# A change to a kernel

A Trainium2 kernel in raw Bass. Each change is traced through the code before it is run; then its result is given, and at the end why.

## The inputs

From the reference program:

~~~python
D_MODEL = 1024
BATCH = 1
SEQ = 128
DEPTH = 2
DEC_BATCH = 1
DEC_SEQ = 512
PAST_LEN = 128
GRID_W = 64
N_EVEN = (DEPTH + 1) // 2
N_ODD = DEPTH // 2
D_MIX = D_MODEL
D_A = D_MIX // 2
H_A = 4
DH_A = D_A // H_A
CHUNK = 128
D_RG = D_MIX // 2
H_RG = 8
BLK_RG = D_RG // H_RG
CONV_W = 4
RG_C = 8.0
HEAD_DIM = 64
N_HEADS = D_MIX // HEAD_DIM
N_KV = 4
GQA = N_HEADS // N_KV
WINDOW = 128
QBLK = 128
ROPE_BASE = 10000.0
D_FF = 4 * D_MODEL
N_MOD = 6
EPS = 1e-6
NEG_INF = -1e30
kernel_name = 'hybrid_dit_gmlp_rglru_swa_step'
~~~

The reference program's inputs, by name, type and shape:

~~~text
x_prompt: float32 [1, 128, 1024]
x_sample: float32 [1, 512, 1024]
c: float32 [1, 1024]
state_rglru: float32 [1, 1, 2, 512]
cache_k: float32 [1, 1, 128, 4, 64]
cache_v: float32 [1, 1, 128, 4, 64]
c_ctx: float32 [1024]
w_mod: float32 [2, 1024, 6144]
b_mod: float32 [2, 6144]
norm_mix_pre: float32 [2, 1024]
norm_mix_post: float32 [2, 1024]
norm_ffn_pre: float32 [2, 1024]
norm_ffn_post: float32 [2, 1024]
w_ffn_in: float32 [2, 1024, 4096]
w_ffn_out: float32 [2, 4096, 1024]
w_in_even: float32 [1, 1024, 2048]
w_out_even: float32 [1, 1024, 1024]
gmlp_norm: float32 [1, 512]
gmlp_ws: float32 [1, 4, 128, 128]
gmlp_bs: float32 [1, 4, 128]
rg_conv_w: float32 [1, 2, 4, 512]
rg_conv_b: float32 [1, 2, 512]
rg_wa: float32 [1, 2, 8, 64, 64]
rg_ba: float32 [1, 2, 512]
rg_wi: float32 [1, 2, 8, 64, 64]
rg_bi: float32 [1, 2, 512]
rg_lambda: float32 [1, 2, 512]
w_qkv: float32 [1, 1024, 1536]
w_out_odd: float32 [1, 1024, 1024]
attn_sink: float32 [1, 16]
~~~

## The kernel

This version passes the check below. Parts that the changes do not touch are left out, as marked.

~~~python
from contextlib import ExitStack
import numpy as np
import concourse.bass as bass
from concourse import mybir
P = 128
D = 1024
KD = D // P
TT = 5
TOK = TT * P
LAT = 4
FF = 4 * D
FC = FF // 512
HD = 64
NKV = 4
N_MOD = 6
RAWN = 2
RING = 6
AS = 6
EPS = 1e-6
G_MIX, G_FFN, CW, CB, BA, BI, LAM, ST, BS, NCOL = 0, 16, 32, 64, 72, 80, 88, 96, 104, 108
def schedule():
    loads, steps = [], []
    n = dict(block=0, a=0, b=0, m=0)
    def load(kind, **spec):
        blocks = 0 if kind == "mod" else 2
        loads.append(dict(kind=kind, first=n["block"], blocks=blocks, m=n["m"], **spec))
        n["block"] += blocks
        return len(loads) - 1
    def step(kind, uses_a=0, uses_b=0, uses_m=0, frees=0, **spec):
        s = dict(kind=kind, a=n["a"], b=n["b"], m=n["m"], split=[], **spec)
        n["a"] += uses_a
        n["b"] += uses_b
        n["m"] += uses_m
        if frees:
            done = n.setdefault("freed", 0)
            s["split"] = list(range(done + RING, done + RING + frees))
            n["freed"] = done + frees
        s["frees"] = frees
        steps.append(s)
        return s
    pend = []
    def flush():
        if pend:
            kind, layer, c, half, k = pend.pop()
            step(kind, uses_m=1, layer=layer, c=c, half=half, n=k)
    cb, nread, nvec = [0], [0], [0]
    def mod(layer, c, half):
        flush()
        ld = load("mod", layer=layer, c=c, half=half, kh=0, n=nread[0], vec=None)
        load("mod", layer=layer, c=c, half=half, kh=1, n=nread[0], vec=None)
        step("mod", uses_m=1, layer=layer, c=c, half=half, ld=ld, n=cb[0])
        pend.append(("modfin", layer, c, half, cb[0]))
        cb[0] += 1
        nread[0] += 1
    def vec_load(layer, c, half):
        v = nvec[0]
        nvec[0] += 1
        ld = load("mod", layer=layer, c=c, half=half, kh=0, n=None, vec=v)
        load("mod", layer=layer, c=c, half=half, kh=1, n=None, vec=v)
        return dict(v=v, ld=ld, half=(layer, c, half))
    def vec_sum(vec):
        flush()
        step("vsum", uses_m=1, v=vec["v"], n=cb[0])
        pend.append(("vfin", *vec["half"], cb[0]))
        cb[0] += 1
    def apair(what, tile, src, col, part=None, ld=None, norm=0, kh=0):
        if ld is None:
            ld = load("acols", src=src, col=col)
        j = loads[ld]["first"]
        if part == 0:
            return step("A", uses_a=0, what=what, tile=tile, j=j, parts=(0,), fin=False, norm=norm, kh=kh), ld
        return step("A", uses_a=2, frees=2, what=what, tile=tile, j=j, parts=(1,) if part == 1 else (0, 1), fin=True, norm=norm, kh=kh), ld
    def bgroup(what, nb, t, j, ph=None):
        step("B", uses_b=1, frees=4 if t == TT - 1 else 0, what=what, nb=nb, t=t, j=j, ph=ph)
    def bhalf(src, nb, kh):
        return loads[load("bcols", src=src, col=512 * nb, kh=kh)]["first"]
    def bload(src, nb):
        j = bhalf(src, nb, 0)
        bhalf(src, nb, 1)
        return j
    tcount = [0]
    def P_(ph, t, parts=("post", "pre")):
        for part in parts:
            if (part == "post" and ph) or (part == "pre" and ph < 4):
                step(part, ph=ph, t=t, yb=n["b"] - 1)
    def T_(ph, t, cut=True):
        step("T", uses_m=2, ph=ph, t=t, n=tcount[0])
        if cut:
            cut_()
    def cut_():
        of = next(s for s in reversed(steps) if s["kind"] == "T")
        step("cut", ph=of["ph"], t=of["t"], tm=of["m"], n=tcount[0])
        tcount[0] += 1
    def normed(ph, t):
        if t > 1:
            T_(ph, t - 2, cut=False)
        P_(ph, t, ("post",))
        if t > 1:
            cut_()
        P_(ph, t, ("pre",))
    def gate_out(layer, c, half):
        step("gout", q=gate_no(layer, c, half))
    def gate_in(layer, c, half):
        step("gin", q=gate_no(layer, c, half), layer=layer, c=c, half=half)
    def ffn(layer, fillers, late, ahead=None, vec=()):
        fill, vec = list(fillers), list(vec)
        ph = 1 if layer == 0 else 3
        def tiles(nt, part=None, ld=None):
            ld = apair("ffn", nt + 32 * layer, ("w1", layer), nt * P, part, ld, ph)[1]
            steps[-1]["by_rows"] = nt == 4 * FC - 2
            return ld
# ... lines 112 to 185 left out
    def rg(tile, d):
        step("rg", uses_a=2, tile=tile, d=d)
    def root(tile):
        step("root", tile=tile)
    fill = [(0, 2, 0), (0, 2, 1), (0, 3, 0), (0, 3, 1)]
    after = {("v", 0): [(rg, 0, 0)], ("v", 1): [(rg, 0, 1), (mod, *fill[0])], ("v", 2): [(root, 0)], ("v", 4): [(rg, 1, 0)],
             ("u", 0): [(rg, 1, 1), (step, "vroot"), (mod, *fill[1])], ("u", 1): [(root, 1)], ("u", 2): [(rg, 2, 0), (mod, *fill[2])],
             ("u", 3): [(rg, 2, 1)], ("u", 4): [(root, 2)]}
    for what, nb in (("v", 1), ("u", 0)):
# ... lines 195 to 225 left out
    for nb in (0, 1):
# ... lines 227 to 244 left out
    units = [(g, t) for t in range(TT) for g in range(NKV)]
    last = len(units) - 1
    def unit(kind, i, **uses):
        step(kind, n=i, g=units[i][0], t=units[i][1], **uses)
    def turn(i, kts):
        step("TR", n=i, g=units[i][0], t=units[i][1], kts=[kt for kt in kts if kt < len(key_tiles(units[i][1]))])
    def around(i):
        unit("S", i, heads=(0, 1))
        unit("max", i, heads=(0, 1))
        if i:
            unit("sums", i - 1)
        if i > 1 + NKV:
            turn(i - 2, (0, 1))
        if i > 2:
            unit("rest", i - 3)
        unit("S", i, heads=(2, 3))
        unit("exps", i, heads=(0, 1))
        if i < last:
            unit("Q", i + 1, uses_m=1)
        unit("max", i, heads=(2,))
        if i > 1:
            turn(i - 2, (2, 3) if i > 1 + NKV else (0,))
        unit("max", i, heads=(3,))
        if i < last:
            unit("queries", i + 1, u=n["m"] - 1)
        unit("exps", i, heads=(2, 3))
        if i > 1:
            unit("PV", i - 2, uses_m=1, alone=False)
    k_read = {}
    def keys_turned(t, group=None):
        k_read[t] = n["m"]
        step("kT", uses_m=1, t=t, group=group)
    for nb in (2, 0, 1):
        j = j_kv if nb == 2 else bload(("w_qkv",), nb)
        for t in range(TT):
# ... lines 280 to 295 left out
            if nb == 0 and t == 4:
                gate_out(1, 2, 1)
            step("rope", nb=nb, t=t, group=group, pu=k_read[t - 2] if nb == 2 and t > 2 else None)
            if nb == 1 and t == 1:
                unit("Q", 0, uses_m=1)
                unit("queries", 0, u=n["m"] - 1)
            if nb == 1 and t in (2, 3):
                around(t - 2)
        if nb == 2:
            step("kvout", group=group - t)
    for i in range(2, last + 1):
        around(i)
    def wout(nb, t, j, **spec):
        bgroup("wout", nb, t, j, ph=3)
        steps[-1].update(spec)
    j0 = bload(("w_out_odd",), 0)
    wout(0, 0, j0, pt=True)
    unit("sums", last)
    wout(0, 1, j0, pt=True)
    unit("rest", last - 2)
    for i in (last - 1, last):
        unit("PV", i, uses_m=1, alone=True)
        unit("rest", i)
    for nb in (0, 1):
        j = bload(("w_out_odd",), nb) if nb else j0
# ... lines 321 to 354 left out
def gate_no(layer, c, half):
    return 4 * layer + 2 * (c == 5) + half
def key_tiles(t):
    if t == 0:
        return [0]
    return sorted([TT] + list(range(max(1, t - 1), min(LAT, t + 1) + 1)), key=key_slot)
def key_slot(k):
    return {0: 0, 1: 1, 2: 2, TT: 3, 3: 4, 4: 5}[k]
def mask_start(t):
    return {0: P, 1: 2 * P, 4: 4 * P}.get(t, 0)
def pv_steps(n):
    return sum(len(key_tiles(t)) for t in range(TT) for _ in range(NKV) if t * NKV + _ < n)
def hybrid_step(nc, A):
    f32, f32r, bf16 = mybir.dt.float32, mybir.dt.float32r, mybir.dt.bfloat16
    ALU, ACT, AX = mybir.AluOpType, mybir.ActivationFunctionType, mybir.AxisListType
    LOADS, STEPS = schedule()
    ctx = ExitStack()
    with ctx:
        def sb(name, shape, dt=f32):
            return ctx.enter_context(nc.sbuf_tensor(name, shape, dt))
        def alias(name, shape, dt=f32):
            with nc.sbuf_tensor(name, shape, dt) as t:
                return t
        def sem(name):
            return ctx.enter_context(nc.semaphore(name))
        X = sb("X", [P, TT, D])
        EARLY_H = alias("EARLY_H", [P, 2 * KD * TOK])
        HH = sb("HH", [P, KD, TOK], f32r)
        HL = sb("HL", [P, KD, TOK], f32r)
        WHF = alias("WHF", [P, RING * 1024])
        WH = sb("WH", [P, RING, 1024], f32r)
        WL = sb("WL", [P, RING, 1024], f32r)
        RAW = sb("RAW", [P, RAWN, 2048])
        MX = alias("MX", [P, 2 * AS * TOK])
        MXR = alias("MXR", [P, 2 * AS * TOK], f32r)
        AH = sb("AH", [P, AS, TOK], f32r)
        AL = sb("AL", [P, AS, TOK], f32r)
        ACCR = alias("ACCR", [P, TT, D], f32r)
        ACC = sb("ACC", [P, TT, D])
        GG = sb("GG", [P, 4, D])
        QS = alias("QS", [P, 2, 512], f32r)
        HF = sb("HF", [P, KD, P])
        PART = sb("PART", [P, 512])
        Q2B = sb("Q2B", [P, 512])
        GC = sb("GC", [P, 8, 2, 4])
        GCB = sb("GCB", [P, 2, 2, 2, 4])
        GCN = sb("GCN", [P, 2, 2, 2, 4])
        IDN = sb("IDN", [P, P])
        CC = sb("CC", [P, 2, KD])
        CSG = sb("CSG", [P, 2, KD])
        CL = sb("CL", [P, KD, 32])
        MODC = sb("MODC", [P, 2, 4, KD, 2])
        PC = sb("PC", [P, NCOL])
        BC = sb("BC", [P, 2, N_MOD * KD])
        STAT = sb("STAT", [P, TT, 6])
        EPSC = sb("EPSC", [P, 1])
        LG = sb("LG", [P, 4, 8])
        NCL = sb("NCL", [P, 8])
        NS = sb("NS", [P, 8])
        SV = sb("SV", [P, TT, 3])
        AST = sb("AST", [P, 2, 6, 4])
        SINK = sb("SINK", [P, 16])
        NSINK = sb("NSINK", [P, 16])
        ONES = sb("ONES", [P, 32])
        PS = ctx.enter_context(nc.psum_tensor("PS", [P, 8, 512], f32))
        PSF = PS[:, :, :].rearrange("p b n -> p (b n)")
        U = ACC[:, :, 0:512]
        V = ACC[:, :, 512:1024]
        XR = MX[:, 0:2560].rearrange("p (j n) -> p j n", j=4)
        GT = MX[:, 2560:5120].rearrange("p (j n) -> p j n", j=4)
        BD = MX[:, 5120:7168].rearrange("p (w d j n) -> p w d j n", w=2, d=2, j=4)
        GMN = MX[:, 7168:7680]
        YBH, YBL = (MXR[:, c:c + 2560].rearrange("p (j n) -> p j n", j=4) for c in (0, 2560))
        YAH, YAL = ACCR[:, :, 512:1024], MXR[:, 5120:7680].rearrange("p (t n) -> p t n", t=TT)
        VSUM = [GG[:, 1 - i, :].rearrange("p (v n) -> p v n", v=2) for i in (0, 1)]
        GGF = GG[:, :, :].rearrange("p v n -> p (v n)")
        RG = [GGF[:, i * TOK:(i + 1) * TOK] for i in range(6)]
        RR, II, TH = RG[0:2], RG[2:4], RG[4:6]
        WST, WSR = HF[:, 0:4, :], HF[:, 4:8, :]
        SHEET, SHEET2 = HF[0:NCOL, 0, :], HF[0:2 * N_MOD * KD, 1, :]
        KH = AH[:, :, :].rearrange("p s n -> p (s n)")[:, 0:3072].rearrange("p (g n) -> p g n", g=NKV)
        KL = AL[:, :, :].rearrange("p s n -> p (s n)")[:, 0:3072].rearrange("p (g n) -> p g n", g=NKV)
        QK2 = GGF[:, 0:512]
        ROPE = GGF[:, 512:1024].rearrange("p (w t n) -> p w t n", w=2, t=LAT)
        KTOK = GGF[:, 1024:2048].rearrange("p (s n) -> p s n", s=4)
        Q2 = [PART[:, :], Q2B[:, :]]
        Z = GGF.rearrange("p (u h n) -> p u h n", u=2, h=4)
        XCB = sb("XCB", [P, 2 * TOK])
        XC = [XCB[:, i * TOK:(i + 1) * TOK] for i in range(2)]
        YG = XCB[:, 0:D]
        MASK = XCB[:, 0:896]
        PT_LOAD = next(i for i, ld in enumerate(LOADS) if ld.get("src") == ("w_out_odd",)) + 1
        def weights_t(i, kt):
            if i < NKV:
                return HF[:, 4 * (i % 2):4 * (i % 2) + 4, :].rearrange("p h n -> p (h n)")
            return RAW[:, (PT_LOAD - 6) % RAWN, 512 * kt:512 * kt + 512]
        def vv(t):
            c = AS * TOK * (t // 3) + 3072 + 256 * (t % 3)
            return MX[:, c:c + 256]
        def k_tok(t):
            return KTOK[:, {0: 0, TT: 1}.get(t, 2 + t % 2), :]
        HALF_H = KD * TOK // 2
        EARLY = {2: MX[:, 0:2048], 3: MX[:, 2048:4096], 4: GGF[:, 0:2048],
                 5: EARLY_H[:, HALF_H:HALF_H + 2048], 6: EARLY_H[:, 3 * HALF_H:3 * HALF_H + 2048],
                 7: GGF[:, 2048:4096]}
        RAW_NO = {ld: r for r, ld in enumerate(i for i in range(len(LOADS)) if i not in EARLY)}
        RAW_LD = sorted(RAW_NO)
# ... lines 462 to 472 left out
        b_free = [sem(f"b_free{i}") for i in range(2)]
        m_ready = [sem(f"m_ready{i}") for i in range(2)]
        m_free = [sem(f"m_free{i}") for i in range(2)]
# ... lines 476 to 496 left out
        k_out, k_hi, q_hi, q_split, sink_in = sem("k_out"), sem("k_hi"), sem("q_hi"), sem("q_split"), sem("sink_in")
        qk_ready, v_done = sem("qk_ready"), sem("v_done")
        s_done, z_ready, e_ready, p_ready, nm_ready, es_ready = (sem("s_done"), sem("z_ready"), sem("e_ready"),
                                                                 sem("p_ready"), sem("nm_ready"), sem("es_ready"))
        pt_mm = [sem(f"pt_mm{i}") for i in range(2)]
        pt_ready = [sem("pt_ready_dve"), sem("pt_ready_act")]
        PT_TILES, done = [], [0, 0]
        for t in range(TT):
            for g in range(NKV):
                nk = len(key_tiles(t))
                for kt in range(nk):
# ... lines 508 to 510 left out
        stored = sem("stored")
        def upto(eng, pair, n):
            eng.wait_ge(pair[n % 2], n // 2 + 1)
        def input_ready(eng, n):
            for half in (0, 1):
                eng.wait_ge(h_lo[half], n)
        HEAD, TAIL = slice(0, 256), slice(256, TOK)
        EARLY_OUT = [s["b"] for s in STEPS if s.get("pt")]
        CHUNK_B = [s["b"] + 1 for s in STEPS if s["kind"] == "G2" and s["t"] == TT - 1]
        PV_M = [s["m"] for s in STEPS if s["kind"] == "PV"]
        KT_M = [s["m"] for s in STEPS if s["kind"] == "kT"][-1]
        SHEET_M = [s["m"] for s in STEPS if s["kind"] == "sheet"][0]
        PART_M = [s["m"] for s in STEPS if s["kind"] in ("modfin", "vfin")]
        MOD_M = [s["m"] for s in STEPS if s["kind"] in ("mod", "vsum")]
        VSUM_M = [s["m"] for s in STEPS if s["kind"] == "vsum"]
        YA_M = [s["m"] for s in STEPS if s["kind"] == "ya"]
        Q_M = [s["m"] for s in STEPS if s["kind"] == "Q"]
        QKV_B = [s["b"] for s in STEPS if s["kind"] == "B" and s["what"] == "qkv"][-1]
        def xt_banks(t):
            return [PS[:, 2 * (t % 3) + q, :] for q in (0, 1)]
        def first_h(f):
            return ACC[:, :, P * f:P * f + P]
        def junk(ph):
            return XCB[:, 0:D] if ph == 0 else GG[:, 2 if ph % 2 else 0, :]
        OUT_LATE = LOADS[PT_LOAD + 1]["first"] % RING
        assert OUT_LATE + 2 <= RING
        ZX = WHF[:, 1024 * OUT_LATE:1024 * OUT_LATE + 2048].rearrange("p (h n) -> p h n", h=4)
        def weights_of(i):
            if i < NKV:
                return GGF[:, 2048 + 512 * i:2560 + 512 * i].rearrange("p (h n) -> p h n", h=4)
            return (Z[:, 0, :, :], ZX, Z[:, 1, :, :])[(i - NKV) % 3]
        def gate_of(tile):
            return (GT[:, 3, :], XR[:, 3, :], XC[0], XC[1])[tile]
        def step_done(eng, s):
            if s["kind"] == "A":
                upto(eng, a_ready, s["a"] + 1)
            elif s["kind"] == "B":
                upto(eng, b_ready, s["b"])
            elif s["kind"] == "G2":
                upto(eng, b_ready, s["b"] + 1)
        def conv(eng, V_, link, d, j):
            if j == 0:
                upto(eng, m_free, SHEET_M)
# ... lines 554 to 564 left out
                        ins.then_inc(xc_ready[d], 1)
                    else:
                        link(ins)
        def pt_copies(eng, copy, i, who, kts):
            for q, (unit, kt, by, _) in enumerate(PT_TILES):
                if unit == i and by == who and kt in kts:
                    upto(eng, pt_mm, q)
                    if i:
                        upto(eng, m_ready, PV_M[i - 1])
                    copy(weights_t(i, kt), PS[:, 4 + q % 2, :]).then_inc(pt_ready[who], 1)
        def w_view(ld, b):
            place = raw(ld)
            k = LOADS[ld]["kind"]
            if k == "acols":
                return place.rearrange("p (k n) -> p k n", k=KD)[:, :, P * b:P * b + P]
            return place[:, 1024 * b:1024 * b + 1024]
        def ring_view(buf, ld, j):
            k = LOADS[ld]["kind"]
            if k == "acols":
                return buf[:, j % RING, :].rearrange("p (k n) -> p k n", k=KD)
            return buf[:, j % RING, :]
        BLOCK_LOAD = {}
        for i, ld in enumerate(LOADS):
            for b in range(ld["blocks"]):
                BLOCK_LOAD[ld["first"] + b] = (i, b)
        def raw_arrived(eng, ld):
            if ld in EARLY:
                eng.wait_ge(early_in[ld], 16)
            else:
                eng.wait_ge(raw_in[RAW_NO[ld] % RAWN], 16 * (RAW_NO[ld] // RAWN + 1))
        def dram_view(ld):
            k = ld["kind"]
# ... lines 597 to 612 left out
        def raw(i):
            return EARLY[i] if i in EARLY else RAW[:, RAW_NO[i] % RAWN, :]
        def raw_dst(i, ld):
            k = {"mod": 4, "w2": 2, "acols": KD, "bcols": 4}[ld["kind"]]
            return raw(i).rearrange("p (k n) -> p k n", k=k)
        def a_bank(a):
            base = 1024 * (a % 2) + 256
            return PSF[:, base:base + TOK]
        def m_bank(u):
            return PS[:, 6 + u % 2, :]
        def modc(layer, c):
            return MODC[:, layer, {0: 0, 1: 1, 3: 2, 4: 3}[c], :, :]
        GATES = [nc.dram_tensor(f"gates{q}", (2, 512), f32).ap() for q in range(8)]
        block = ctx.enter_context(nc.Block())
        @block.sync
        def _(sp):
            for t in range(TT):
                rows = A["x_prompt"][0] if t == 0 else A["x_sample"][0, (t - 1) * P:t * P, :]
                sp.dma_start(X[:, t, :], rows).then_inc(x_in[t], 16)
            for i, ld in enumerate(LOADS):
                if i in EARLY:
                    sp.dma_start(raw_dst(i, ld), dram_view(ld)).then_inc(early_in[i], 16)
                    continue
                if RAW_NO[i] >= RAWN:
                    old = LOADS[RAW_LD[RAW_NO[i] - RAWN]]
                    if old["kind"] == "mod" and old["vec"] is not None:
                        sp.wait_ge(vec_read, 4 * old["vec"] + 2 * old["kh"] + 2)
                    elif old["kind"] == "mod" and old["kh"] == 0:
                        sp.wait_ge(mod_read, old["n"] + 1)
                    elif old["kind"] == "mod":
                        upto(sp, m_ready, old["m"])
                    else:
                        sp.wait_ge(w_lo, old["first"] + 2)
                    if i == PT_LOAD + RAWN:
                        upto(sp, m_ready, PV_M[-1])
                sp.dma_start(raw_dst(i, ld), dram_view(ld)).then_inc(raw_in[RAW_NO[i] % RAWN], 16)
            for t in range(TT):
                sp.wait_ge(x_new, 3 * TT + t + 1)
                dst = A["y_prompt"][0] if t == 0 else A["y_sample"][0, (t - 1) * P:t * P, :]
                sp.dma_start(dst, X[:, t, :]).then_inc(stored, 16)
            sp.wait_ge(stored, 16 * (2 + TT))
            sp.wait_ge(k_out, 16)
        @block.scalar
        def _(act):
            own = [0]
            def link(ins):
                own[0] += 1
                ins.then_inc(act_done, 1)
                act.wait_ge(act_done, own[0])
# ... lines 662 to 671 left out
            def split(s, soon=False):
                for j, freed_by in s["split"]:
                    if (j in s["soon"]) != soon:
                        continue
                    ld, b = BLOCK_LOAD[j]
                    raw_arrived(act, ld)
                    if soon:
                        act.wait_ge(w_used, s["soon"][j])
                    else:
                        step_done(act, freed_by)
                    nc.scalar.copy(ring_view(WH, ld, j), w_view(ld, b)).then_inc(w_hi, 1)
            for s in STEPS:
# ... lines 684 to 834 left out
                elif k == "B":
# ... lines 836 to 849 left out
                    elif s["what"] == "qkv" and s["nb"] == 2:
                        act.wait_ge(b_ready[b % 2], b // 2 + 1)
                        nc.scalar.copy(vv(s["t"]), PS[:, 4 + b % 2, 256:512]).then_inc(v_done, 1)
                elif k == "l1in":
                    upto(act, b_ready, CHUNK_B[FC - 1])
                    act.wait_ge(x_new, 2 * TT)
                    for first, src, n_ in ((0, 4, 1), (1, 0, 3), (4, 3, 3)):
                        act.dma_start(MASK[:, P * first:P * (first + n_)], A["mask"][:, P * src:P * (src + n_)]).then_inc(l1_in[0], 16)
                    act.dma_start(ROPE, A["rope"].rearrange("p (w t n) -> p w t n", w=2, t=LAT)).then_inc(l1_in[1], 16)
                    act.dma_start(k_tok(TT), A["cache_k"][0, 0].rearrange("p g d -> p (g d)")).then_inc(l1_in[2], 16)
                    act.dma_start(vv(TT), A["cache_v"][0, 0].rearrange("p g d -> p (g d)")).then_inc(l1_in[3], 16)
# ... lines 861 to 863 left out
                elif k == "kT":
                    u, c = s["m"], P * key_slot(s["t"])
                    act.wait_ge(m_ready[u % 2], u // 2 + 1)
                    nc.scalar.copy(KH[:, :, c:c + P], m_bank(u).rearrange("p (g n) -> p g n", g=NKV)).then_inc(k_hi, 1)
                elif k == "kvout":
                    upto(act, b_free, s["group"])
# ... lines 870 to 872 left out
                elif k == "exps":
                    i, z = s["n"], s["n"] % 2
                    nk = P * len(key_tiles(s["t"]))
                    act.wait_ge(nm_ready, 2 * i + 1 + s["heads"][0] // 2)
                    for h in s["heads"]:
                        nc.scalar.activation(weights_of(i)[:, h, 0:nk], weights_of(i)[:, h, 0:nk], ACT.Exp, scale=0.125,
                                             bias=AST[:, z, 1, h:h + 1], accum_out=AST[:, z, 2, h:h + 1]).then_inc(e_ready, 1)
                    if 3 in s["heads"]:
                        act.wait_ge(sink_in, i + 1)
                        nc.scalar.activation(AST[:, z, 3, :], AST[:, z, 4, :], ACT.Exp).then_inc(es_ready, 1)
                elif k == "TR":
                    if s["n"] == NKV:
                        act.wait_ge(w_lo, LOADS[PT_LOAD]["first"] + 2)
                    pt_copies(act, nc.scalar.copy, s["n"], 1, s["kts"])
                elif k == "PV":
                    i, g, t = s["n"], s["g"], s["t"]
                    if s["alone"]:
                        pt_copies(act, nc.scalar.copy, i, 1, range(4))
                    u = s["m"]
                    act.wait_ge(m_ready[u % 2], u // 2 + 1)
                    nc.scalar.copy(HH[:, 2 * g:2 * g + 2, t * P:t * P + P], m_bank(u)[:, 0:256].rearrange("p (k n) -> p k n", k=2))\
# ... lines 894 to 896 left out
        def _(pool):
            def query_split(i):
                g, t = i % NKV, i // NKV
                if i > 1:
                    upto(pool, m_ready, Q_M[i - 2])
                q = ACC[:, t, 256 * g:256 * g + 256].rearrange("p (h d) -> p h d", h=4)
                hi, lo = (Q2[i % 2].rearrange("p (h w d) -> p h w d", h=4, w=2)[:, :, w, :] for w in (0, 1))
                nc.gpsimd.tensor_copy(hi.bitcast(f32r), q).then_inc(q_hi, 1)
                pool.wait_ge(q_hi, i + 1)
                nc.gpsimd.tensor_tensor(lo, q, hi, ALU.subtract).then_inc(q_split, 1)
            for s in STEPS:
                k = s["kind"]
                if k == "sums":
                    i, z = s["n"], s["n"] % 2
                    nk = P * len(key_tiles(s["t"]))
                    pool.wait_ge(sum_ready, i + 1)
                    inv = AST[:, z, 5, :].unsqueeze(2).broadcast_to([P, 4, nk])
                    w = weights_of(i)[:, :, 0:nk]
                    nc.gpsimd.tensor_tensor(w, w, inv, ALU.mult).then_inc(p_ready, 1)
                if k == "rope" and (s["nb"], s["t"]) == (1, 0):
                    upto(pool, b_free, s["group"])
                    query_split(0)
                if k == "Q":
                    if s["n"] + 1 == NKV:
                        pool.wait_ge(qk_ready, 3 * LAT)
                    if s["n"] < TT * NKV - 1:
                        query_split(s["n"] + 1)
                if k == "exps" and 3 in s["heads"]:
                    i, z = s["n"], s["n"] % 2
                    if i == 0:
                        pool.wait_ge(const_in[9], 16)
                    pool.wait_ge(nm_ready, 2 * i + 2)
                    nc.gpsimd.tensor_tensor(AST[:, z, 4, :], SINK[:, 4 * s["g"]:4 * s["g"] + 4], AST[:, z, 1, :], ALU.add)\
                        .then_inc(sink_in, 1)
                if s["kind"] == "cut":
                    t = s["t"]
                    pool.wait_ge(h_hi, 2 * s["n"] + 2)
                    cols = slice(t * P, t * P + P)
                    nc.gpsimd.tensor_tensor(HL[:, 4:8, cols], HF[:, 4:8, :], HH[:, 4:8, cols].bitcast(f32), ALU.subtract)\
                        .then_inc(h_lo[1], 1)
                if k == "B" and s["what"] == "u" and s["t"] == TT - 1:
                    pool.wait_ge(h_sum, 3)
                for j, _ in s["split"]:
                    ld, b = BLOCK_LOAD[j]
                    pool.wait_ge(w_hi, j + 1)
                    for piece in (0, 1):
                        cut = (lambda v: v[:, 4 * piece:4 * piece + 4, :]) if LOADS[ld]["kind"] == "acols" else \
                            (lambda v: v[:, 512 * piece:512 * piece + 512])
                        ins = nc.gpsimd.tensor_tensor(cut(ring_view(WL, ld, j)), cut(w_view(ld, b)),
                                                      cut(ring_view(WH, ld, j)).bitcast(f32), ALU.subtract)
                    ins.then_inc(w_lo, 1)
        @block.vector
        def _(dve):
            own = [0]
            V_ = nc.vector
            def link(ins):
                own[0] += 1
                ins.then_inc(dve_done, 1)
                dve.wait_ge(dve_done, own[0])
# ... lines 956 to 962 left out
            def scans(d, j):
                seg = lambda lo, hi: slice(lo, hi) if d == 0 else slice(hi - 1, lo - 1 if lo else None, -1)
                link(V_.tensor_tensor_scan(TH[d][:, seg(0, P)], RR[d][:, seg(0, P)], II[d][:, seg(0, P)], 0.0, ALU.mult, ALU.add))
                link(V_.tensor_tensor_scan(TH[d][:, seg(P, TOK)], RR[d][:, seg(P, TOK)], II[d][:, seg(P, TOK)],
                                           PC[:, ST + 4 * d + j:ST + 4 * d + j + 1], ALU.mult, ALU.add))
                end = P - 1 if d == 0 else 0
                V_.tensor_copy(NS[:, 4 * d + j:4 * d + j + 1], TH[d][:, end:end + 1]).then_inc(h_ready, 1)
            def remainder(i):
                u, g, t = PV_M[i], i % NKV, i // NKV
                dve.wait_ge(mix_hi, i + 1)
                cols = slice(t * P, t * P + P)
                V_.tensor_tensor(HL[:, 2 * g:2 * g + 2, cols], m_bank(u)[:, 0:256].rearrange("p (k n) -> p k n", k=2),
                                 HH[:, 2 * g:2 * g + 2, cols].bitcast(f32), ALU.subtract).then_inc(m_free[u % 2], 1)
# ... lines 976 to 992 left out
            def y_in_acc(s):
                if s["ph"] % 2:
                    upto(dve, b_free, s["yb"])
                    upto(dve, b_free, s["yb"] - TT)
                else:
                    upto(dve, b_free, s["yb"] - 1)
                    upto(dve, b_free, s["yb"])
            nmod = nchain = nkt = nscale = 0
            for s in STEPS:
# ... lines 1002 to 1285 left out
                elif k == "ya":
                    u, t = s["m"], s["t"]
                    upto(dve, m_ready, u)
                    V_.tensor_copy(YAH[:, t, :], m_bank(u)).then_inc(ya_hi, 1)
                    dve.wait_ge(ya_hi, t + 1)
                    V_.tensor_tensor(YAL[:, t, :], m_bank(u), YAH[:, t, :].bitcast(f32), ALU.subtract).then_inc(m_free[u % 2], 1)
                elif k == "max":
                    i, t, z = s["n"], s["t"], s["n"] % 2
# ... lines 1294 to 1299 left out
                    if i == NKV and h0 == 0:
                        dve.wait_ge(k_out, 16)
                        dve.wait_ge(qk_ready, 3 * LAT)
                    if i > NKV + 1 and h0 == 0:
                        upto(dve, pt_mm, pv_steps(i - 2) - 1)
                    for h in s["heads"]:
                        dve.wait_ge(s_done, 4 * i + h + 1)
                        V_.tensor_tensor_reduce(out=weights_of(i)[:, h, 0:nk], in0=PS[:, h, 0:nk], in1=MASK[:, m0:m0 + nk], scale=1.0,
                                                scalar=-3.0e38, op0=ALU.add, op1=ALU.max, accum_out=AST[:, z, 0, h:h + 1])\
                            .then_inc(z_ready, 1)
                    if s["heads"][-1] % 2:
                        h0 = s["heads"][-1] - 1
                        dve.wait_ge(z_ready, 4 * i + h0 + 2)
                        two, sink = slice(h0, h0 + 2), slice(4 * s["g"] + h0, 4 * s["g"] + h0 + 2)
                        V_.scalar_tensor_tensor(AST[:, z, 1, two], AST[:, z, 0, two], -0.125, NSINK[:, sink], ALU.mult, ALU.min)                            .then_inc(nm_ready, 1)
# ... lines 1315 to 1319 left out
                    dve.wait_ge(es_ready, i + 1)
                    link(V_.tensor_tensor(AST[:, z, 2, :], AST[:, z, 2, :], AST[:, z, 3, :], ALU.add))
                    V_.reciprocal(AST[:, z, 5, :], AST[:, z, 2, :]).then_inc(sum_ready, 1)
                elif k == "TR":
                    if s["n"] == NKV:
                        dve.wait_ge(w_lo, LOADS[PT_LOAD]["first"] + 2)
                    pt_copies(dve, V_.tensor_copy, s["n"], 0, s["kts"])
                elif k == "PV" and s["alone"]:
                    pt_copies(dve, V_.tensor_copy, s["n"], 0, range(4))
        @block.tensor
        def _(pe):
            MM = nc.tensor.matmul
            TR = nc.tensor.transpose
            def split3(out, w, x, first, last):
                (wh, wl), (xh, xl) = w, x
                MM(out, wh, xh, start=first, stop=False)
                MM(out, wh, xl, start=False, stop=False)
                return MM(out, wl, xh, start=False, stop=last)
            def a_acquire(a):
                if a >= 2:
                    pe.wait_ge(a_free[a % 2], a // 2)
            def b_acquire(b):
                if b >= 2:
                    pe.wait_ge(b_free[b % 2], b // 2)
            def m_acquire(u):
                if u >= 2:
                    pe.wait_ge(m_free[u % 2], u // 2)
            RANGE = ((0, 256), (256, TOK))
            def first_rows(i, j, kts):
                wh = WH[:, j % RING, :].rearrange("p (k n) -> p k n", k=KD)
                wl = WL[:, j % RING, :].rearrange("p (k n) -> p k n", k=KD)
                for kt in kts:
                    pe.wait_ge(h0_lo, kt + 1)
                    for c0, c1 in RANGE:
                        ins = split3(a_bank(i)[:, c0:c1], (wh[:, kt, :], wl[:, kt, :]), (HH[:, kt, c0:c1], HL[:, kt, c0:c1]),
                                     kt == 0, kt == KD - 1)
                return ins
            ntiles = 0
            for s in STEPS:
# ... lines 1359 to 1568 left out
                elif k == "Q":
                    u, g, t = s["m"], s["g"], s["t"]
                    m_acquire(u)
                    pe.wait_ge(q_split, s["n"] + 1)
                    for h in range(4):
                        ins = TR(m_bank(u)[:, P * h:P * h + P], Q2[s["n"] % 2][:, P * h:P * h + P], IDN[:, :])
                    ins.then_inc(m_ready[u % 2], 1)
                elif k == "S":
# ... lines 1577 to 1582 left out
                    for h in s["heads"]:
                        if i:
                            pe.wait_ge(z_ready, 4 * (i - 1) + h + 1)
                        q = QS[:, i % 2, P * h:P * h + P]
                        out, keys = PS[:, h, 0:P * nt], slice(P * slot, P * (slot + nt))
                        MM(out, q, KH[:, g, keys], start=True, stop=False)
                        ins = MM(out, q, KL[:, g, keys], start=False, stop=True)
                        ins.then_inc(s_done, 1)
                elif k in ("TR", "PV"):
                    i, g, t = s["n"], s["g"], s["t"]
                    keys = key_tiles(t)
                    base = pv_steps(i)
                    if k == "TR" or s["alone"]:
                        pe.wait_ge(p_ready, i + 1)
                    if k == "TR" and i == 0:
                        upto(pe, b_free, QKV_B - 1)
                        upto(pe, b_free, QKV_B)
                    if i == TT * NKV - 2:
                        for b in EARLY_OUT:
                            upto(pe, b_free, b)
                    def transposed(kt):
                        q = base + kt
                        if q >= 2:
                            _, _, by, count = PT_TILES[q - 2]
                            pe.wait_ge(pt_ready[by], count)
                        for h in range(4):
                            ins = TR(PS[:, 4 + q % 2, P * h:P * h + P], weights_of(i)[:, h, P * kt:P * kt + P], IDN[:, :])
                        ins.then_inc(pt_mm[q % 2], 1)
                    def values(kt, u):
                        _, _, by, count = PT_TILES[base + kt]
                        pe.wait_ge(pt_ready[by], count)
                        pt = weights_t(i, kt).rearrange("p (a s n) -> p s a n", a=2, s=2)
                        for par in (0, 1):
                            ins = MM(PS[64 * par:64 * par + 64, 6 + u % 2, 0:256], vv(keys[kt])[:, HD * g:HD * g + HD],
                                     pt[:, par, :, :], start=(kt == 0), stop=(kt == len(keys) - 1))
                        return ins
                    if k == "TR":
                        for kt in s["kts"]:
                            transposed(kt)
                        continue
                    u = s["m"]
                    m_acquire(u)
                    if i == 0:
                        pe.wait_ge(v_done, TT)
                        pe.wait_ge(l1_in[3], 16)
                    if s["alone"]:
                        transposed(0)
                    for kt in range(1, len(keys)):
                        if s["alone"]:
                            transposed(kt)
                        values(kt - 1, u)
                    values(len(keys) - 1, u).then_inc(m_ready[u % 2], 1)
_W = ["x_prompt", "x_sample", "c", "cache_k", "cache_v", "c_ctx", "w_mod", "b_mod", "norm_mix_post", "norm_ffn_post",
      "w_ffn_in", "w_ffn_out", "w_in_even", "w_out_even", "gmlp_norm", "gmlp_ws", "rg_wa", "rg_wi", "w_qkv", "w_out_odd",
      "attn_sink"]
# ... lines 1638 to 1649 left out
    row, col = (pos // grid).astype(np.float32)[:, None] * inv, (pos % grid).astype(np.float32)[:, None] * inv
    cos = np.concatenate([np.cos(row), np.cos(row), np.cos(col), np.cos(col)], 1)
    sin = np.concatenate([-np.sin(row), np.sin(row), -np.sin(col), np.sin(col)], 1)
    rope = np.stack([cos, sin]).reshape(2, LAT, P, HD).transpose(2, 0, 1, 3).reshape(P, -1).astype(np.float32)
    return dict(ident=np.eye(P, dtype=np.float32), sel=sel, mask=mask, rope=np.ascontiguousarray(rope))
def kernel(**inputs):
# ... lines 1656 to 1665 left out
    A = {n: nc.dram_tensor(f"in_{n}", a.shape, mybir.dt.from_np(a.dtype), kind="ExternalInput").ap() for n, a in arrays.items()}
    for n, shape in outs.items():
        A[n] = nc.dram_tensor(f"out_{n}", shape, mybir.dt.float32, kind="ExternalOutput").ap()
# ... lines 1669 to 1674 left out
~~~

## The check

Each version is built for the chip and then run in the instruction-level simulator with its race detector on. The run must end, and the outputs must be finite and agree with the reference within bounds. A version can fail by a data race, a semaphore race, a deadlock, NaN or inf, wrong values, a read of memory that it has not written, or a refusal by the build. The simulator fills memory that was never written with NaN and refuses most reads of bytes that still belong to an earlier tile.

## Change 1, to the kernel above

~~~diff
--- before.py
+++ after.py
@@ -247,29 +247,35 @@
     def unit(kind, i, **uses):
         step(kind, n=i, g=units[i][0], t=units[i][1], **uses)
     def turn(i, kts):
-        step("TR", n=i, g=units[i][0], t=units[i][1], kts=[kt for kt in kts if kt < len(key_tiles(units[i][1]))])
+        step("TR", uses_m=1 if i < NKV else 0, n=i, g=units[i][0], t=units[i][1],
+             kts=[kt for kt in kts if kt < len(key_tiles(units[i][1]))])
     def around(i):
         unit("S", i, heads=(0, 1))
         unit("max", i, heads=(0, 1))
         if i:
             unit("sums", i - 1)
+        if 2 < i <= 2 + NKV:
+            unit("PV", i - 3, uses_m=1)
         if i > 1 + NKV:
             turn(i - 2, (0, 1))
-        if i > 2:
+        if i > 2 + NKV:
             unit("rest", i - 3)
         unit("S", i, heads=(2, 3))
         unit("exps", i, heads=(0, 1))
         if i < last:
             unit("Q", i + 1, uses_m=1)
+        asked = n["m"] - 1
         unit("max", i, heads=(2,))
+        if 2 < i <= 2 + NKV:
+            unit("rest", i - 3)
         if i > 1:
             turn(i - 2, (2, 3) if i > 1 + NKV else (0,))
+        if i < last:
+            unit("queries", i + 1, u=asked)
         unit("max", i, heads=(3,))
-        if i < last:
-            unit("queries", i + 1, u=n["m"] - 1)
         unit("exps", i, heads=(2, 3))
-        if i > 1:
-            unit("PV", i - 2, uses_m=1, alone=False)
+        if i > 1 + NKV:
+            unit("PV", i - 2, uses_m=1)
     k_read = {}
     def keys_turned(t, group=None):
         k_read[t] = n["m"]
@@ -296,14 +302,14 @@
             if nb == 0 and t == 4:
                 gate_out(1, 2, 1)
             step("rope", nb=nb, t=t, group=group, pu=k_read[t - 2] if nb == 2 and t > 2 else None)
-            if nb == 1 and t == 1:
+            if nb == 0 and t == 4:
                 unit("Q", 0, uses_m=1)
                 unit("queries", 0, u=n["m"] - 1)
-            if nb == 1 and t in (2, 3):
-                around(t - 2)
+            if nb == 1 and t < 4:
+                around(t)
         if nb == 2:
             step("kvout", group=group - t)
-    for i in range(2, last + 1):
+    for i in range(NKV, last + 1):
         around(i)
     def wout(nb, t, j, **spec):
         bgroup("wout", nb, t, j, ph=3)
@@ -311,10 +317,12 @@
     j0 = bload(("w_out_odd",), 0)
     wout(0, 0, j0, pt=True)
     unit("sums", last)
+    turn(last - 1, range(4))
+    unit("rest", last - 2)
     wout(0, 1, j0, pt=True)
-    unit("rest", last - 2)
+    turn(last, range(4))
     for i in (last - 1, last):
-        unit("PV", i, uses_m=1, alone=True)
+        unit("PV", i, uses_m=1)
         unit("rest", i)
     for nb in (0, 1):
         j = bload(("w_out_odd",), nb) if nb else j0
@@ -363,7 +371,7 @@
 def mask_start(t):
     return {0: P, 1: 2 * P, 4: 4 * P}.get(t, 0)
 def pv_steps(n):
-    return sum(len(key_tiles(t)) for t in range(TT) for _ in range(NKV) if t * NKV + _ < n)
+    return sum(len(key_tiles(t)) for t in range(1, TT) for _ in range(NKV) if t * NKV + _ < n)
 def hybrid_step(nc, A):
     f32, f32r, bf16 = mybir.dt.float32, mybir.dt.float32r, mybir.dt.bfloat16
     ALU, ACT, AX = mybir.AluOpType, mybir.ActivationFunctionType, mybir.AxisListType
@@ -444,9 +452,14 @@
         YG = XCB[:, 0:D]
         MASK = XCB[:, 0:896]
         PT_LOAD = next(i for i, ld in enumerate(LOADS) if ld.get("src") == ("w_out_odd",)) + 1
+        LAST = TT * NKV - 1
         def weights_t(i, kt):
             if i < NKV:
-                return HF[:, 4 * (i % 2):4 * (i % 2) + 4, :].rearrange("p h n -> p (h n)")
+                return ACC[:, 0, 512 * (i % 2):512 * (i % 2) + 512]
+            if i == LAST and kt:
+                return HF[:, 4 * (kt - 1):4 * kt, :].rearrange("p h n -> p (h n)")
+            if i == LAST:
+                return RAW[:, (PT_LOAD - 6) % RAWN, 512 * 3:512 * 4]
             return RAW[:, (PT_LOAD - 6) % RAWN, 512 * kt:512 * kt + 512]
         def vv(t):
             c = AS * TOK * (t // 3) + 3072 + 256 * (t % 3)
@@ -501,7 +514,7 @@
         pt_mm = [sem(f"pt_mm{i}") for i in range(2)]
         pt_ready = [sem("pt_ready_dve"), sem("pt_ready_act")]
         PT_TILES, done = [], [0, 0]
-        for t in range(TT):
+        for t in range(1, TT):
             for g in range(NKV):
                 nk = len(key_tiles(t))
                 for kt in range(nk):
@@ -525,6 +538,8 @@
         VSUM_M = [s["m"] for s in STEPS if s["kind"] == "vsum"]
         YA_M = [s["m"] for s in STEPS if s["kind"] == "ya"]
         Q_M = [s["m"] for s in STEPS if s["kind"] == "Q"]
+        TR_M = [s["m"] for s in STEPS if s["kind"] == "TR" and s["n"] < NKV]
+        GATE_PART = [s["m"] for s in STEPS if s["kind"] == "modfin" and (s["layer"], s["c"]) == (1, 2)][-1]
         QKV_B = [s["b"] for s in STEPS if s["kind"] == "B" and s["what"] == "qkv"][-1]
         def xt_banks(t):
             return [PS[:, 2 * (t % 3) + q, :] for q in (0, 1)]
@@ -565,13 +580,20 @@
                         ins.then_inc(xc_ready[d], 1)
                     else:
                         link(ins)
+        def pt_bank(i, kt):
+            if i >= LAST - 1:
+                return PS[:, (3 * (i - LAST + 1) + kt) % 4, :]
+            return PS[:, 4 + (pv_steps(i) + kt) % 2, :]
         def pt_copies(eng, copy, i, who, kts):
             for q, (unit, kt, by, _) in enumerate(PT_TILES):
                 if unit == i and by == who and kt in kts:
                     upto(eng, pt_mm, q)
-                    if i:
+                    if i < LAST:
                         upto(eng, m_ready, PV_M[i - 1])
-                    copy(weights_t(i, kt), PS[:, 4 + q % 2, :]).then_inc(pt_ready[who], 1)
+                    else:
+                        eng.wait_ge(s_done, 4 * (LAST + 1))
+                        upto(eng, m_ready, PV_M[LAST - NKV])
+                    copy(weights_t(i, kt), pt_bank(i, kt)).then_inc(pt_ready[who], 1)
         def w_view(ld, b):
             place = raw(ld)
             k = LOADS[ld]["kind"]
@@ -880,14 +902,19 @@
                     if 3 in s["heads"]:
                         act.wait_ge(sink_in, i + 1)
                         nc.scalar.activation(AST[:, z, 3, :], AST[:, z, 4, :], ACT.Exp).then_inc(es_ready, 1)
+                elif k == "TR" and s["n"] < NKV:
+                    u, i = s["m"], s["n"]
+                    upto(act, m_ready, u)
+                    act.wait_ge(q_split, 2 * (i % 2) + 2)
+                    if i > 1:
+                        upto(act, m_ready, PV_M[i - 2])
+                    nc.scalar.copy(weights_t(i, 0), m_bank(u)).then_inc(m_free[u % 2], 1)
                 elif k == "TR":
                     if s["n"] == NKV:
                         act.wait_ge(w_lo, LOADS[PT_LOAD]["first"] + 2)
                     pt_copies(act, nc.scalar.copy, s["n"], 1, s["kts"])
                 elif k == "PV":
                     i, g, t = s["n"], s["g"], s["t"]
-                    if s["alone"]:
-                        pt_copies(act, nc.scalar.copy, i, 1, range(4))
                     u = s["m"]
                     act.wait_ge(m_ready[u % 2], u // 2 + 1)
                     nc.scalar.copy(HH[:, 2 * g:2 * g + 2, t * P:t * P + P], m_bank(u)[:, 0:256].rearrange("p (k n) -> p k n", k=2))\
@@ -913,14 +940,17 @@
                     inv = AST[:, z, 5, :].unsqueeze(2).broadcast_to([P, 4, nk])
                     w = weights_of(i)[:, :, 0:nk]
                     nc.gpsimd.tensor_tensor(w, w, inv, ALU.mult).then_inc(p_ready, 1)
+                if k == "rope" and (s["nb"], s["t"]) == (0, 3):
+                    upto(pool, b_free, s["group"] - 3)
+                    upto(pool, m_ready, GATE_PART)
+                    query_split(0)
                 if k == "rope" and (s["nb"], s["t"]) == (1, 0):
                     upto(pool, b_free, s["group"])
-                    query_split(0)
-                if k == "Q":
-                    if s["n"] + 1 == NKV:
-                        pool.wait_ge(qk_ready, 3 * LAT)
-                    if s["n"] < TT * NKV - 1:
-                        query_split(s["n"] + 1)
+                if k == "Q" and s["n"] < LAST:
+                    g, t = (s["n"] + 1) % NKV, (s["n"] + 1) // NKV
+                    if t:
+                        pool.wait_ge(qk_ready, LAT * (1 + g // 2) + t)
+                    query_split(s["n"] + 1)
                 if k == "exps" and 3 in s["heads"]:
                     i, z = s["n"], s["n"] % 2
                     if i == 0:
@@ -1300,7 +1330,10 @@
                     if i == NKV and h0 == 0:
                         dve.wait_ge(k_out, 16)
                         dve.wait_ge(qk_ready, 3 * LAT)
-                    if i > NKV + 1 and h0 == 0:
+                    if i == NKV + 2 and h0 == 0:
+                        for u in TR_M[-2:]:
+                            upto(dve, m_ready, u)
+                    elif i > NKV + 2 and h0 == 0:
                         upto(dve, pt_mm, pv_steps(i - 2) - 1)
                     for h in s["heads"]:
                         dve.wait_ge(s_done, 4 * i + h + 1)
@@ -1320,12 +1353,10 @@
                     dve.wait_ge(es_ready, i + 1)
                     link(V_.tensor_tensor(AST[:, z, 2, :], AST[:, z, 2, :], AST[:, z, 3, :], ALU.add))
                     V_.reciprocal(AST[:, z, 5, :], AST[:, z, 2, :]).then_inc(sum_ready, 1)
-                elif k == "TR":
+                elif k == "TR" and s["n"] >= NKV:
                     if s["n"] == NKV:
                         dve.wait_ge(w_lo, LOADS[PT_LOAD]["first"] + 2)
                     pt_copies(dve, V_.tensor_copy, s["n"], 0, s["kts"])
-                elif k == "PV" and s["alone"]:
-                    pt_copies(dve, V_.tensor_copy, s["n"], 0, range(4))
         @block.tensor
         def _(pe):
             MM = nc.tensor.matmul
@@ -1592,30 +1623,39 @@
                     i, g, t = s["n"], s["g"], s["t"]
                     keys = key_tiles(t)
                     base = pv_steps(i)
-                    if k == "TR" or s["alone"]:
+                    if k == "TR":
                         pe.wait_ge(p_ready, i + 1)
-                    if k == "TR" and i == 0:
+                    if k == "TR" and i == NKV:
                         upto(pe, b_free, QKV_B - 1)
                         upto(pe, b_free, QKV_B)
-                    if i == TT * NKV - 2:
-                        for b in EARLY_OUT:
-                            upto(pe, b_free, b)
                     def transposed(kt):
                         q = base + kt
-                        if q >= 2:
-                            _, _, by, count = PT_TILES[q - 2]
+                        if i == LAST - 1 or (i == LAST and kt == 0):
+                            pe.wait_ge(z_ready, 4 * (LAST + 1))
+                        elif i == LAST or q >= 2:
+                            _, _, by, count = PT_TILES[q - (4 if i == LAST else 2)]
                             pe.wait_ge(pt_ready[by], count)
                         for h in range(4):
-                            ins = TR(PS[:, 4 + q % 2, P * h:P * h + P], weights_of(i)[:, h, P * kt:P * kt + P], IDN[:, :])
+                            ins = TR(pt_bank(i, kt)[:, P * h:P * h + P], weights_of(i)[:, h, P * kt:P * kt + P], IDN[:, :])
                         ins.then_inc(pt_mm[q % 2], 1)
                     def values(kt, u):
-                        _, _, by, count = PT_TILES[base + kt]
-                        pe.wait_ge(pt_ready[by], count)
+                        if i < NKV:
+                            upto(pe, m_free, TR_M[i])
+                        else:
+                            _, _, by, count = PT_TILES[base + kt]
+                            pe.wait_ge(pt_ready[by], count)
                         pt = weights_t(i, kt).rearrange("p (a s n) -> p s a n", a=2, s=2)
                         for par in (0, 1):
                             ins = MM(PS[64 * par:64 * par + 64, 6 + u % 2, 0:256], vv(keys[kt])[:, HD * g:HD * g + HD],
                                      pt[:, par, :, :], start=(kt == 0), stop=(kt == len(keys) - 1))
                         return ins
+                    if k == "TR" and i < NKV:
+                        u = s["m"]
+                        m_acquire(u)
+                        for h in range(4):
+                            ins = TR(m_bank(u)[:, P * h:P * h + P], weights_of(i)[:, h, 0:P], IDN[:, :])
+                        ins.then_inc(m_ready[u % 2], 1)
+                        continue
                     if k == "TR":
                         for kt in s["kts"]:
                             transposed(kt)
@@ -1625,13 +1665,9 @@
                     if i == 0:
                         pe.wait_ge(v_done, TT)
                         pe.wait_ge(l1_in[3], 16)
-                    if s["alone"]:
-                        transposed(0)
-                    for kt in range(1, len(keys)):
-                        if s["alone"]:
-                            transposed(kt)
-                        values(kt - 1, u)
-                    values(len(keys) - 1, u).then_inc(m_ready[u % 2], 1)
+                    for kt in range(len(keys)):
+                        ins = values(kt, u)
+                    ins.then_inc(m_ready[u % 2], 1)
 _W = ["x_prompt", "x_sample", "c", "cache_k", "cache_v", "c_ctx", "w_mod", "b_mod", "norm_mix_post", "norm_ffn_post",
       "w_ffn_in", "w_ffn_out", "w_in_even", "w_out_even", "gmlp_norm", "gmlp_ws", "rg_wa", "rg_wi", "w_qkv", "w_out_odd",
       "attn_sink"]
~~~

### Trace

1. The diff, hunk by hunk.
- `turn`/`around`: TR of units 0–3 takes an m slot (banks 6/7); PV of units 0–3 moves to `around(i+3)`; `rest` and `queries` move.
- qkv loop: Q(0) moves to nb=0, t=4; `around(0..3)` run inside nb=1, t=0..3.
- Tail: `turn(18)`, `turn(19)` replace the `alone` path.
- `pv_steps`, `PT_TILES`: tile 0 is dropped.
- `weights_t`: units 0–3 go to `ACC[:,0,…]`; unit 19 to RAW columns 1536–2047 and HF.
- `TR_M`, `GATE_PART`, `pt_bank` (banks 0–3 for units 18, 19), waits in `pt_copies`.
- ACT: new copy for TR<4. Pool: `query_split(0)` earlier, new `qk_ready` counts.
- DVE: new waits in `max`. PE: new TR path, waits in `transposed` and `values`; the `EARLY_OUT` wait is removed.

2. The m sequence, with q0 the slot of Q(0). around(0): Q1=q0+1. around(1): Q2=+2. around(2): Q3=+3, TR0=+4. around(3): PV0=+5, Q4=+6, TR1=+7. around(4): PV1=+8, Q5=+9, TR2=+10. around(5): PV2=+11, Q6=+12, TR3=+13. around(6): PV3=+14, Q7=+15, PV4=+16. Left-out lines 280–295 may add steps. `m_acquire(u)` needs u−2 freed.
- TR0 needs Q2, freed by `queries` in around(1). PV0 needs Q3, freed by `queries` earlier in step order.
- TR1 needs PV0, freed by `rest(0)`, which stands before `turn(1)`.
- PV4 needs PV3, freed by `rest(3)` in around(6). Q7 needs TR3, freed by the ACT copy.
Every free precedes its acquire in step order. `asked` is read directly after Q, so it names Q(i+1).

3. Does the move of PV0 break `pe.wait_ge(v_done, TT)`? v_done counts the nb=2 groups, which run first. It is met long before.

4. ACC[:,0] as store of transposed weights. `query_split(i)` reads `ACC[:, 0, 256*g:256*g+256]`. Unit 0 overwrites columns 0–511, the queries of units 0, 1: wait `q_split >= 2`. Unit 1 overwrites 512–1023, units 2, 3: wait `q_split >= 4`. The subtract that raises q_split is the last reader of q, and the `q_hi` wait precedes it. `query_split(3)` is issued at Q(2) in around(1), before TR1. Units 2, 3 wait for `PV_M[i-2]`, the PE reader of the same half. PE reads through `upto(pe, m_free, TR_M[i])`, raised by the copy itself. Write, read and overwrite are all ordered. `ACC[:,0,512:]` is written at nb=1, t=0 and is ordered before the copy through pool's `b_free` wait and q_split.

5. Dtype. HF, RAW, ACC and MX are all f32, so the PV matmul keeps f32 on both operands. ACT reads PSUM and writes SBUF; pool touches SBUF only. All legal.

6. Pool's query waits. At rope (0,3), `group - 3` is the group nb=0, t=0, which writes units 0, 1. Q(0) then issues `query_split(1)`, same group. Rope (1,0) waits for `b_free` of nb=1, t=0 before Q(1) issues `query_split(2)`. For t≥1 the order is nb=2, 0, 1 with four ropes each: counts 1–4, 5–8, 9–12. Unit 4 (g=0, t=1) waits 4·1+1=5; unit 6 (g=2, t=1) waits 9; unit 19 waits 12, which equals the old `3 * LAT`. `query_split(4)` is issued at Q(3) in around(2), after all nb=0 ropes. The counts agree.

7. Does Q2[0]=PART collide with the mod partial sums? `upto(pool, m_ready, GATE_PART)` orders the write after the last (1,2) modfin on PE. Whether a later mod step uses PART is in left-out lines.

8. weights_of(i<4) is `GGF[2048+512i : 2560+512i]`, disjoint from QK2, ROPE and KTOK (0–2047), so running beside the ropes is safe. Unit 4 writes Z0=GGF[0:2048] after `k_out` and `qk_ready >= 12`. Unit 5 writes ZX. Unit 6 writes Z1=GGF[2048:4096], read by TR0–TR3: the loop over `TR_M[-2:]` waits for TR2 and TR3 on their own parities; TR0 and TR1 are earlier increments of one of these semaphores or earlier PE matmuls. The PSUM page of the Trainium skill states that matmuls complete in program order. Unit 7 waits `pt_mm` index `pv_steps(5)-1`=2, the last tile of unit 4 (three keys), the previous user of Z0. Correct.

9. Banks 4/5. The first use is TR4 in around(6), behind `b_free` of QKV_B−1 and QKV_B. q=0, 1 need no copy wait; q≥2 waits for copy q−2. The counts in `PT_TILES` come from left-out lines 508–510.

10. RAW store, unit 4: copies wait `w_lo` and `PV_M[3]`. In around(6) PV3 stands before `turn(4,(0,1))` on PE, so no cycle forms.

11. Tail banks. Unit 18 (three keys) uses banks 0, 1, 2; unit 19 uses 3, 0, 1. `z_ready >= 80` means all score reads are done. For unit 19, kt=1, q−4 = base19−3 = unit 18 kt 0, bank 0; kt=2 gives unit 18 kt 1, bank 1. Both match. Later writers of banks 0–3 (A steps) follow PV19 on PE, which waited for each copy of unit 19; PV18 waited for unit 18's.

12. The removed `EARLY_OUT` wait guarded banks 4/5 against the alone transposes, which now use banks 0–3. `wout(0,0)`, `wout(0,1)` still write banks 4/5 after unit 17's copies; PV17 ends around(19) and waited for all of them. The PE handler for `pt` is left out.

13. Unit 19's stores. kt=0 goes to RAW slot 3; t=4 has three keys, so units 16–18 use slots 0–2 only. The last reader is PV15 (t=3, four keys) = `PV_M[LAST - NKV]`, which is waited for. kt=1, 2 go to HF[0:4], HF[4:8], which QS aliases. The last reader is S(19), and `s_done >= 80` covers it; earlier HF users precede QS writes. SP reloads RAW after `PV_M[-1]`. `RAW_NO` is unchanged, as no load moved.

14. Tail deadlock? PE: wout00, TR18, wout01, TR19, PV18, PV19. TR18 needs p_ready 19 from sums(18) in around(19). TR19 needs sums(19), scheduled earlier. PV18 acquires PV16's slot (Q19, PV16, PV17, PV18), freed by `rest(16)` in around(19); PV19 needs `rest(17)`. Splits attached to steps follow the unchanged B order. A split in nb=1, t=4 on pool follows around(3) and needs only the B group. No cycle.

15. AST parity. `sums(i-1)` keeps its place. Moving `queries` before `max` head 3 on DVE waits on Q(i+1), which needs pool's `query_split(i+1)`, issued one round earlier. QS[(i+1)%2] was last read by S(i−1), which precedes Q(i+1) on PE.

16. S(0) now starts at nb=1, t=0, writing banks 0–3 and reading KH/KL; its `max` reads MASK. Its first waits (lines 1577–1582, 1294–1299) and the placement of the last kT are left out; the printed lines show no conflict.

17. No fault follows from the printed lines. The riskiest new access is the ACT overwrite of `ACC[:,0]`, closed by `act.wait_ge(q_split, 2 * (i % 2) + 2)`; next is the HF write over QS, closed by `s_done >= 80`. The remaining risk is a race in left-out lines around the earlier S(0) and PART. A pass is forecast.

Verdict before the run: it passes the check (chance of passing: 70 in 100).

### Result

The version passed the check.

## Why change 1 passed

A near version failed with a data race:

~~~text
PsumBankConflict: PSUM bank conflict (core 0): DVE READ(PS) and the earlier PE WRITE(PS) both use PSUM bank 0, partitions 0-31, and nothing orders them: the earlier instruction is PE instruction #4175 and engine DVE is only synchronized with PE instructions through #4164.
Prior Instruction I-10292 :  PE Matmult wait:S[p_ready]>=1 out=[dt.float32@PS_set+384:[[4096, 128], [1, 128]]] in=[dt.float32@IDN_set:[[128, 128], [1, 128]], dt.float32@GG_set+2048:[[4096, 128], [1, 128]]] start_tensor_calc=True stop_tensor_calc=True is_transpose=True tile_size=(128, 128) tile_position=(0, 0) 
[cut]
~~~

From that version to this one (the hunks that bear on the fault; 13 others are left out):

~~~diff
--- before.py
+++ after.py
@@ -248,5 +248,6 @@
         step(kind, n=i, g=units[i][0], t=units[i][1], **uses)
     def turn(i, kts):
-        step("TR", n=i, g=units[i][0], t=units[i][1], kts=[kt for kt in kts if kt < len(key_tiles(units[i][1]))])
+        step("TR", uses_m=1 if i < NKV else 0, n=i, g=units[i][0], t=units[i][1],
+             kts=[kt for kt in kts if kt < len(key_tiles(units[i][1]))])
     def around(i):
         unit("S", i, heads=(0, 1))
@@ -568,16 +582,17 @@
                         link(ins)
         def pt_bank(i, kt):
-            if i < NKV:
-                return PS[:, 0:4, 384:512]
-            return PS[:, 4 + (pv_steps(i) + kt) % 2, :].rearrange("p (h n) -> p h n", h=4)
+            if i >= LAST - 1:
+                return PS[:, (3 * (i - LAST + 1) + kt) % 4, :]
+            return PS[:, 4 + (pv_steps(i) + kt) % 2, :]
         def pt_copies(eng, copy, i, who, kts):
             for q, (unit, kt, by, _) in enumerate(PT_TILES):
                 if unit == i and by == who and kt in kts:
                     upto(eng, pt_mm, q)
-                    if i < NKV:
-                        eng.wait_ge(q_split, 2 * (i % 2) + 2)
-                    if i:
+                    if i < LAST:
                         upto(eng, m_ready, PV_M[i - 1])
-                    copy(weights_t(i, kt).rearrange("p (h n) -> p h n", h=4), pt_bank(i, kt)).then_inc(pt_ready[who], 1)
+                    else:
+                        eng.wait_ge(s_done, 4 * (LAST + 1))
+                        upto(eng, m_ready, PV_M[LAST - NKV])
+                    copy(weights_t(i, kt), pt_bank(i, kt)).then_inc(pt_ready[who], 1)
         def w_view(ld, b):
             place = raw(ld)
@@ -888,4 +903,11 @@
                         act.wait_ge(sink_in, i + 1)
                         nc.scalar.activation(AST[:, z, 3, :], AST[:, z, 4, :], ACT.Exp).then_inc(es_ready, 1)
+                elif k == "TR" and s["n"] < NKV:
+                    u, i = s["m"], s["n"]
+                    upto(act, m_ready, u)
+                    act.wait_ge(q_split, 2 * (i % 2) + 2)
+                    if i > 1:
+                        upto(act, m_ready, PV_M[i - 2])
+                    nc.scalar.copy(weights_t(i, 0), m_bank(u)).then_inc(m_free[u % 2], 1)
                 elif k == "TR":
                     if s["n"] == NKV:
@@ -1604,23 +1624,25 @@
                     keys = key_tiles(t)
                     base = pv_steps(i)
-                    if k == "TR" or s["alone"]:
+                    if k == "TR":
                         pe.wait_ge(p_ready, i + 1)
                     if k == "TR" and i == NKV:
                         upto(pe, b_free, QKV_B - 1)
                         upto(pe, b_free, QKV_B)
-                    if i == TT * NKV - 2:
-                        for b in EARLY_OUT:
-                            upto(pe, b_free, b)
                     def transposed(kt):
                         q = base + kt
-                        if q >= 2 or i in range(1, NKV):
-                            _, _, by, count = PT_TILES[q - (1 if i < NKV else 2)]
+                        if i == LAST - 1 or (i == LAST and kt == 0):
+                            pe.wait_ge(z_ready, 4 * (LAST + 1))
+                        elif i == LAST or q >= 2:
+                            _, _, by, count = PT_TILES[q - (4 if i == LAST else 2)]
                             pe.wait_ge(pt_ready[by], count)
                         for h in range(4):
-                            ins = TR(pt_bank(i, kt)[:, h, :], weights_of(i)[:, h, P * kt:P * kt + P], IDN[:, :])
+                            ins = TR(pt_bank(i, kt)[:, P * h:P * h + P], weights_of(i)[:, h, P * kt:P * kt + P], IDN[:, :])
                         ins.then_inc(pt_mm[q % 2], 1)
                     def values(kt, u):
-                        _, _, by, count = PT_TILES[base + kt]
-                        pe.wait_ge(pt_ready[by], count)
+                        if i < NKV:
+                            upto(pe, m_free, TR_M[i])
+                        else:
+                            _, _, by, count = PT_TILES[base + kt]
+                            pe.wait_ge(pt_ready[by], count)
                         pt = weights_t(i, kt).rearrange("p (a s n) -> p s a n", a=2, s=2)
                         for par in (0, 1):
@@ -1628,4 +1650,11 @@
                                      pt[:, par, :, :], start=(kt == 0), stop=(kt == len(keys) - 1))
                         return ins
+                    if k == "TR" and i < NKV:
+                        u = s["m"]
+                        m_acquire(u)
+                        for h in range(4):
+                            ins = TR(m_bank(u)[:, P * h:P * h + P], weights_of(i)[:, h, 0:P], IDN[:, :])
+                        ins.then_inc(m_ready[u % 2], 1)
+                        continue
                     if k == "TR":
                         for kt in s["kts"]:
~~~

The weak place is PSUM banks 0 to 3. PE writes the scores there (`PS[:, h, 0:P * nt]`) and DVE reads them in `max`. The Trainium skill's page "PSUM — Partial Sum Buffer" says that two engines on one bank and quadrant collide even at disjoint columns, so the guard goes by bank.

The near version sent the transposes of units 0 to 3 to `PS[:, 0:4, 384:512]`, spare columns of those banks. Its message names a PE transpose behind `p_ready>=1`, writing `PS_set+384` from `GG_set+2048`: unit 0, head 0, bank 0. DVE is synchronized with PE only through #4164 and the transpose is #4175. The reader is cut off; it is likely the `max` read of unit 2's scores in bank 0, whose `s_done` wait covers only the earlier score matmul.

This version gives each of those transposes its own slot: `uses_m=1 if i < NKV`, `m_acquire(u)`, output in `m_bank(u)` (bank 6 or 7), ACT copy behind `m_ready`, release by `m_free`. The kernel before the change used banks 4/5 behind `b_free` of `QKV_B`, which the earlier start rules out.

Of the `TR` steps, only those of units 18 and 19 write banks 0 to 3, after `pe.wait_ge(z_ready, 4 * (LAST + 1))`, that is 80, the last score read; banks 0 and 1 are reused behind `pt_ready` of `PT_TILES[q - 4]`. A chip run: not run.

The trace in hindsight. Steps 2 and 11 decided it: the slot order for TR0 to TR3 and the `z_ready` wait at 80. The trace named the ACC overwrite as riskiest and never asked why those transposes avoid banks 0 to 3.

Step 3 is right that the nb=2 groups run first. Step 11 writes "q−4 = base19−3", which is right for kt=1. 

Steps 6, 7, 9, 12 and 16 rested on left-out lines (rope counts, PART, `PT_TILES` counts, the `pt` handler, the first waits of S and `max`). The pass settles these for the simulator, including PART and the earlier S(0).

To carry over. When a change gives a PE output a new PSUM home, check every other engine's access to that bank, not only to those columns, and find the semaphore that orders each against the write. Spare columns of a bank that DVE is reading are not free.
